# A change to a kernel

A Trainium2 kernel in raw Bass. Each change is traced through the code before it is run; then its result is given, and at the end why.

## The inputs

From the reference program:

~~~python
D_MODEL = 1024
BATCH = 1
SEQ = 256
DEPTH = 1
MEM_LEN = 256
EPS = 1e-6
LRU_WIDTH = 512
LRU_BLOCKS = 8
LRU_BLOCK = LRU_WIDTH // LRU_BLOCKS
CONV_WIDTH = 4
LRU_C = 8.0
MLA_HEADS = 8
QK_NOPE = 64
QK_ROPE = 32
QK_HEAD = QK_NOPE + QK_ROPE
V_DIM = 64
Q_LORA = 256
KV_LORA = 128
MLA_WIDTH = MLA_HEADS * V_DIM
ROPE_THETA = 10000.0
Q_BLOCK = 128
MIX_WIDTH = LRU_WIDTH + MLA_WIDTH
OFF_Y = LRU_WIDTH
OFF_CQ = 2 * LRU_WIDTH
OFF_CKV = OFF_CQ + Q_LORA
OFF_KR = OFF_CKV + KV_LORA
IN_COLS = OFF_KR + QK_ROPE
MEM_HEADS = 4
MEM_HEAD_DIM = 128
MEM_WIDTH = MEM_HEADS * MEM_HEAD_DIM
D_FF = 2816
FFN_CONV = 3
DEPTH_2 = 2
HEAD_DIM = 64
N_ATTN_HEADS = D_MODEL // HEAD_DIM
N_DIFF_HEADS = N_ATTN_HEADS // 4
DIL_GROUPS = ((128, 1), (512, 4), (2048, 16))
HEADS_PER_DIL = (N_ATTN_HEADS - N_DIFF_HEADS) // len(DIL_GROUPS)
N_DIL_HEADS = HEADS_PER_DIL * len(DIL_GROUPS)
DIL_WIDTH = N_DIL_HEADS * HEAD_DIM
DIFF_QK_DIM = HEAD_DIM // 2
DIFF_V_WIDTH = N_DIFF_HEADS * HEAD_DIM
def setup_inputs(seed=0):
    out = dict(first_inputs(seed))
    for name, value in second_inputs(seed + 1).items():
        if name != "x":
            out[name + "_2"] = value
    return out
def setup_inputs(seed=0):
    import zlib
    import numpy as np
    out = dict(_drawn_inputs(seed))
    spreads = {}
    factors = {'lru_b_a': 8.0,
     'lru_b_i': 8.0,
     'mem_attn_norm': 6.776,
     'mem_norm': 3.802,
     'mem_q_norm': 3.429,
     'mem_k_norm': 3.421,
     'ffn_conv_b': 3.707,
     'attn_norm_2': 2.848,
     'dil_q_gain_2': 8.0,
     'dil_k_gain_2': 8.0,
     'diff_q_gain_2': 8.0,
     'diff_k_gain_2': 5.434,
     'diff_lambda_q2_2': 6.539,
     'diff_lambda_k2_2': 2.824,
     'diff_out_gain_2': 24.886,
     'hgrn_norm_2': 33.785,
     'hgrn_out_gain_2': 109.476,
     'ffn_norm_2': 8.0,
     'moe_norm_2': 7.232}
    for name, (base, spread) in spreads.items():
        noise = np.random.default_rng([zlib.crc32(name.encode()), seed]).standard_normal(out[name].shape)
        drawn = base * np.exp(spread * noise) if base else spread * noise
        out[name] = __import__('jax').numpy.asarray(drawn.astype(out[name].dtype))
    for name, factor in factors.items():
        out[name] = (out[name] * factor).astype(out[name].dtype)
    return out
~~~

## The kernel

This version passes the check below. Parts that the changes do not touch are left out, as marked.

~~~python
import math
import numpy as np
import concourse.bass as bass
from concourse import mybir
F32 = mybir.dt.float32
I32 = mybir.dt.int32
U32 = mybir.dt.uint32
ALU = mybir.AluOpType
ACT = mybir.ActivationFunctionType
AX = mybir.AxisListType.X
P = 128
S = 256
WORK = 13312
TT = S // P
D = 1024
KD = D // P
EPS = 1e-6
HALF = 512
UNIT = 2048
RAW = 7
SPLIT = 3
LRU_W = 512
LC = LRU_W // P
Q_LORA, KV_LORA, ROPE = 256, 128, 32
HEADS, NOPE, QK, VD = 8, 64, 96, 64
TAIL = Q_LORA + KV_LORA + ROPE
D_FF = 2816
FT = D_FF // P
# ... lines 29 to 32 left out
NE, FE = 8, 3584
ECH = FE // HALF
E_UNITS = 6 * ECH
# ... lines 36 to 43 left out
CONST, N_CONST = offsets([("ident", P), ("ones", P), ("inv_freq", ROPE // 2), ("reset", S),
                          ("chunk_causal", P), ("tie", NE * NE), ("slot", P), ("before", P), ("dist", 4 * (P + S))])
COLS, N_COLS = offsets([("attn_norm", KD), ("mem_attn_norm", KD), ("mem_norm", KD), ("ffn_norm", KD),
                        ("attn_norm_2", KD), ("ffn_norm_2", KD), ("hgrn_norm_2", KD), ("moe_norm_2", KD),
                        ("q_a_norm", 2), ("kv_a_norm", 1), ("lru_out_norm", LC), ("mla_out_norm", LC),
                        ("mem_q_norm", 1), ("mem_k_norm", 1), ("lru_conv_w", 8 * LC), ("lru_conv_b", 2 * LC),
# ... lines 50 to 56 stand in the diff
F32R = mybir.dt.float32r
UNITS_AT, N_FIXED = offsets([("w_in", 4), ("w_in_tail", 2), ("w_uq", 1), ("w_ukv", 1), ("w_out", 4), ("w_mem_kv", 4),
                             ("w_mem_q", 2), ("w_mem_o", 2), ("w_up", FT), ("w_down", FT // 2), ("attn_w_in", 12),
                             ("attn_w_out", 4), ("ffn_gate_up", FT), ("ffn_w_down", FT // 2), ("hgrn_w_in", 16),
                             ("hgrn_w_out", 4)])
N_UNITS = N_FIXED + NE * E_UNITS
FIRST_RAW = N_FIXED % RAW
assert E_UNITS % RAW == 0 and E_UNITS % SPLIT == 0
EXPERT_ORDER = []
for _c in range(ECH + 1):
    if _c < ECH:
        EXPERT_ORDER += [("gate", _c, 0), ("gate", _c, 1), ("up", _c, 0), ("up", _c, 1)]
    if _c > 0:
        EXPERT_ORDER += [("down", _c - 1, 0), ("down", _c - 1, 1)]
UNIT_OF = {u: j for j, u in enumerate(EXPERT_ORDER)}
DIL_SLOPES = [2.0 ** (-8.0 * (h + 1) / 16) for h in range(16)]
NORMS = ["attn_norm", "mem_attn_norm", "mem_norm", "ffn_norm", "attn_norm_2", "ffn_norm_2", "hgrn_norm_2", "moe_norm_2"]
def build(nc, units_d, consts_d, cols_d, rows_d, moe_gain_d, lru_w_d, x_d, mem_d, pos_d, out_d):
# ... lines 75 to 77 left out
    wh = sb("wh", [SPLIT, UNIT], F32R)
    wl = sb("wl", [SPLIT, UNIT], F32R)
# ... lines 80 to 85 left out
    junk = sb("junk", [HALF])
# ... lines 87 to 90 left out
    small = sb("small", [416])
# ... lines 92 to 95 left out
    ps = nc.alloc_psum_tensor("ps", [P, 8, HALF], F32)
# ... lines 97 to 101 left out
    def area(at, *shape, of=None):
        n = int(np.prod(shape))
        assert at + n <= WORK
        v = (work if of is None else of)[:, at:at + n]
        if len(shape) == 2:
            v = v.rearrange("p (a b) -> p a b", a=shape[0])
        if len(shape) == 3:
            v = v.rearrange("p (a b c) -> p a b c", a=shape[0], b=shape[1])
        return v
    def const(name, n, at=0):
        return consts[:, CONST[name] + at:CONST[name] + at + n]
    def col(name, c, n=1):
        return cols[:, COLS[name] + c:COLS[name] + c + n]
    def row(name, n):
        return rows[:, ROWS[name]:ROWS[name] + n]
# ... lines 117 to 136 left out
    def sem(name):
        shared = place.get(name, (name, 0))[0]
        if shared not in sems:
            sems[shared] = nc.alloc_semaphore(shared)
        return sems[shared]
    def reached(name, value):
        return sem(name), value + place.get(name, (name, 0))[1]
# ... lines 144 to 147 left out
    tail = area(0, TT, TAIL)
# ... lines 149 to 154 left out
    z = xrp.rearrange("p a b -> p (a b)")[:, 0:1024].rearrange("p (a b) -> p a b", a=4)
    root = [hP[:, 4 * d:4 * d + 4, :] for d in range(2)]
    mq = area(832, 2 * HEADS, QK)
    mk = area(2368, 2 * HEADS, QK)
# ... lines 159 to 165 stand in the diff
    lru_w = area(11264, 16, P)
    mem = area(0, TT, D)
    memTh, memTl = area(2048, KD, S, of=work_r), area(10240, KD, S, of=work_r)
    eq, ek, ev = area(4096, TT, HALF), area(5120, TT, HALF), area(6144, TT, HALF)
# ... lines 170 to 184 left out
    state = junk[:, 0:512].rearrange("p (h v) -> p h v", h=4)
# ... lines 186 to 195 left out
    Gw = junk[:, 0:256].rearrange("p (t s) -> p t s", t=TT)
# ... lines 197 to 250 left out
    warm = tiny(1)
    mla_gain = tiny(2)
    sp = {k: tiny(8) for k in ("a", "b", "c", "s", "s2", "p", "out")}
# ... lines 254 to 259 stand in the diff
    attn_ms, attn_std = junk[:, 128:208], junk[:, 208:288]
    rh, rl = sb("rh", [KD * NE], F32R), sb("rl", [KD * NE], F32R)
    alpha = sb("alpha", [2, 24])
    rt = junk[:, 324:404].rearrange("p (i t e) -> p i t e", i=5, t=TT)
    rcmp = [area(12288 + 128 * i, TT * NE * NE) for i in range(2)]
    gates = junk[:, 256:290].rearrange("p (e t) -> p e t", t=TT)
    slots = junk[:, 290:324].rearrange("p (e t) -> p e t", t=TT)
# ... lines 267 to 272 left out
    def counted(ins, name, by=1):
# ... lines 274 to 276 left out
    def _(pe):
        def unit(n):
            pe.wait_ge(sem("lo_made"), n + 1)
            return wh[:, n % SPLIT, :], wl[:, n % SPLIT, :]
        def release(n, name):
            released[n] = reached(name, counts[name])
        def split_product(out, terms, first=True, last=True, ready=None):
            for j, (sh, sl, mh, ml) in enumerate(terms):
# ... lines 285 to 375 left out
        def transposes(stage, blocks, banks, evacuated):
            for g in range(0, len(blocks), 4):
                b = banks[(g // 4) % len(banks)]
                if g // 4 >= len(banks):
                    pe.wait_ge(*reached(evacuated, g // 4 - len(banks) + 1))
                for j, src in enumerate(blocks[g:g + 4]):
                    w = src.shape[-1]
                    ins = nc.tensor.transpose(ps[0:w, b, j * P:(j + 1) * P], src, ident)
                counted(ins, stage)
# ... lines 385 to 420 left out
        w = unit(UNITS_AT["w_ukv"])
        pe.wait_ge(*reached("lru_done", 1))
        for t in range(TT):
            for h in range(2):
                ts, hs = slice(t * P, (t + 1) * P), slice(h * HALF, (h + 1) * HALF)
# ... lines 426 to 434 stand in the diff
        transposes("mla_oT_ps", [xn[:, t, c * P:(c + 1) * P] for c in range(LC) for t in range(TT)], [0, 1], "")
        pe.wait_ge(*reached("mla_oT", LC))
        pe.wait_ge(*reached("lru_outT", 1))
# ... lines 438 to 499 left out
        for half in range(2):
# ... lines 501 to 556 left out
        before = const("before", P)
# ... lines 558 to 562 left out
        pe.sem_inc(sem("unit_used"), 3)
# ... lines 564 to 574 left out
        def experts(first, last):
            with nc.tensor.Fori(first, last) as e:
                def unit_of(what):
                    j = UNIT_OF[what]
                    pe.wait_ge(sem("lo_made"), e * E_UNITS + (N_FIXED + j + 1))
# ... lines 580 to 582 left out
                for c in range(ECH + 1):
                    b = 2 * (c % 2)
                    if c < ECH:
                        if c == 0:
                            pe.wait_ge(sem("bank7_free"), e * 3 + 2)
                        pe.wait_ge(sem("hidden"), e * ECH + (c + 1))
# ... lines 589 to 605 left out
                    if c > 0:
# ... lines 607 to 613 left out
                        pe.wait_ge(sem("expert_hid"), e * ECH + d + 1)
# ... lines 615 to 633 left out
        def transposed(e, c):
            pe.wait_ge(sem("hidden"), e * ECH + (c + 3))
            if c == 0:
                pe.wait_ge(sem("out_added"), (e + 1) * 4)
            else:
                pe.wait_ge(sem("expert_hid"), e * ECH + c)
# ... lines 640 to 664 left out
                sp_.dma_start(rows[:], rows_d.partition_broadcast(P)).then_inc(sem("late_params"), 16)
                sp_.dma_start(consts[:, small_consts:], consts_d[:, small_consts:]).then_inc(sem("late_params"), 16)
# ... lines 667 to 691 left out
    def _(act):
        A = nc.scalar.activation
        made = [0]
        def hi_to(m):
            for n in range(made[0], m):
                act.wait_ge(raw_loaded[n % RAW], 16 * (n // RAW + 1))
                if n >= SPLIT:
                    act.wait_ge(*released[n - SPLIT])
                A(wh[:, n % SPLIT, :], raw[:, n % RAW, :], ACT.Copy).then_inc(sem("hi_made"), 1)
            made[0] = max(made[0], m)
        def norm(name, ahead):
# ... lines 703 to 710 left out
            for t in range(TT):
                if name in NORM_NEEDS:
                    act.wait_ge(*reached("x_ready", NORM_NEEDS[name] - (2 if t == 0 else 0)))
                A(xn[:, t, :], src[:, t, :], ACT.Square, accum_out=ssq[:, 2 * i + t:2 * i + t + 1]).then_inc(sem("norm_ssq"), 1)
# ... lines 715 to 719 left out
            dst = memTh if name == "mem_norm" else hTh
            for c in range(KD):
                act.wait_ge(*reached("norm_transposed", 4 * i + c // 2 + 1))
                A(dst[:, c, :], ps[:, c // 2, (c % 2) * S:(c % 2 + 1) * S], ACT.Identity,
                  scale=col(name, c)).then_inc(sem("norm_hi"), 1)
            hi_to(ahead)
        def sqrt_of(dst, src, ready, done):
            act.wait_ge(*reached(ready, 1))
            A(dst, src, ACT.Sqrt).then_inc(sem(done), 1)
        def attention(stage):
# ... lines 730 to 732 left out
            for i in range(n + 1):
# ... lines 734 to 743 left out
                if j >= 0:
# ... lines 745 to 748 left out
                    A(a["pT"][j % 2][:, 0:u["nk"]], ps[:, 2 + j % 2, 0:u["nk"]], ACT.Copy).then_inc(sem(stage + "_att_probsT"), 1)
        def oT_high(stage, groups):
            for g in range(groups):
                act.wait_ge(*reached(stage + "_oT_ps", g + 1))
                A(hTh[:, 2 * g:2 * g + 2, :], ps[:, g, :].rearrange("p (a b) -> p a b", a=2),
                  ACT.Copy).then_inc(sem(stage + "_oT_hi"), 1)
        norm("attn_norm", 3)
        act.wait_ge(*reached("lam_abs", 1))
        A(sp["b"], sp["a"], ACT.Exp, scale=-1.0).then_inc(sem("lam_exp"), 1)
        for j in range(2 * LC):
            act.wait_ge(*reached("lru_in", j + 1))
            c = j % LC
            dst = xrp[:, c, 3:3 + S] if j < LC else yg[:, c, :]
            A(dst, ps[:, (4 + j) % 8, 0:S], ACT.Copy).then_inc(sem("lru_in_copied"), 1)
            if j % 2 == 1:
                hi_to(j // 2 + 4)
        for t in range(TT):
            act.wait_ge(*tile_of("tail", t))
            A(tail[:, t, :], ps[:, 4 + t, 0:TAIL], ACT.Copy).then_inc(sem("tail_copied"), 1)
        hi_to(UNITS_AT["w_ukv"] + 2)
        for d in range(2):
            for c in range(LC):
                act.wait_ge(*reached("lru_gates", d * LC + c + 1))
                A(ra[d][:, c, :], ps[:, d * 4 + c, 0:S], ACT.Sigmoid, bias=col("lru_b_a", d * LC + c))
                A(ri[d][:, c, :], ps[:, d * 4 + c, S:2 * S], ACT.Sigmoid,
                  bias=col("lru_b_i", d * LC + c)).then_inc(sem("lru_sigmoid"), 1)
        act.wait_ge(*reached("gelu_z", 1))
        A(z, z, ACT.Sigmoid, scale=2.0 * math.sqrt(2.0 / math.pi)).then_inc(sem("gelu_sig"), 1)
        act.wait_ge(*reached("softplus", 1))
        act.wait_ge(*reached("lru_sigmoid", 8))
        for d in range(2):
            for c in range(LC):
                s = sp["out"][:, d * LC + c:d * LC + c + 1]
                A(th[d][:, c, :], ra[d][:, c, :], ACT.Tanh, scale=s).then_inc(sem("lru_tanh"), 1)
        act.wait_ge(*reached("lru_tanh", 8))
        for d in range(2):
            A(root[d], th[d][:], ACT.Ln, scale=-1.0, bias=ones[:, 0:1]).then_inc(sem("lru_ln"), 1)
        for d in range(2):
            act.wait_ge(*reached("lru_ln", d + 1))
            A(root[d], root[d], ACT.Exp, scale=-0.5).then_inc(sem("lru_root"), 1)
        for d in range(2):
            for c in range(LC):
                s = sp["out"][:, d * LC + c:d * LC + c + 1]
                A(ra[d][:, c, :], ra[d][:, c, :], ACT.Exp, scale=s).then_inc(sem("lru_a"), 1)
        for d in range(2):
            act.wait_ge(*reached("lru_ln", 2))
            A(th[d][:], th[d][:], ACT.Sqrt, scale=-2.0).then_inc(sem("lru_mult"), 1)
        act.wait_ge(*reached("lru_gated", 1))
        A(th[0][:], ri[0][:], ACT.Square).then_inc(sem("lru_sq"), 1)
        sqrt_of(ri[1][:, 0, :], ri[1][:, 1, :], "lru_ms", "lru_std")
        for j, (t, a, b) in enumerate(((0, 0, 256), (1, 0, 256), (0, 256, 384), (1, 256, 384))):
# ... lines 800 to 804 left out
            A(junk[:, 0:b - a], tail[:, t, a:b], ACT.Square, accum_out=lat["ssq"][:, j:j + 1]).then_inc(sem("latent_ssq"), 1)
        sqrt_of(lat["std"], lat["ms"], "latent_ms", "latent_std")
        act.wait_ge(*reached("lru_scaled", LC))
        A(hTh[:, 0:LC, :], th[0][:], ACT.Copy).then_inc(sem("lru_hi"), 1)
        act.wait_ge(*reached("latent_transposed", 1))
        for c in range(3):
            g = col("q_a_norm", c) if c < 2 else col("kv_a_norm", 0)
# ... lines 812 to 817 stand in the diff
                  ps[:, 4 + 2 * t + h, 0:384].rearrange("p (a b) -> p a b", a=4), ACT.Copy).then_inc(sem("mla_q_copied"), 1)
        for t in range(TT):
            for h in range(2):
                act.wait_ge(*reached("mla_kv", 2 * t + h + 1))
                kv = ps[:, 2 * t + h, :].rearrange("p (a b) -> p a b", a=4)
# ... lines 823 to 839 stand in the diff
            if t == 0:
                act.wait_ge(*reached("latent_ssq", 4))
            else:
                act.wait_ge(*reached("mla_ssq", 1))
            A(junk[:, 0:HALF], mo[:, t, :], ACT.Square, accum_out=osq["ssq"][:, t:t + 1]).then_inc(sem("mla_ssq"), 1)
        sqrt_of(osq["std"], osq["ms"], "mla_ms", "mla_std")
        for c in range(LC):
            act.wait_ge(*reached("mla_oT_ps", c // 2 + 1))
            A(hTh[:, LC + c, :], ps[:, c // 2, (c % 2) * S:(c % 2) * S + S], ACT.Identity,
              scale=col("mla_out_norm", c)).then_inc(sem("mla_oT_hi"), 1)
        hi_to(UNITS_AT["w_mem_kv"] + 2)
# ... lines 851 to 854 left out
        for j in range(6):
            if j % 2 == 0:
                hi_to(UNITS_AT["w_mem_kv"] + j + 4)
            act.wait_ge(*tile_of("mem_in", j))
            dst = (ek, ev, eq)[j // 2]
            A(dst[:, j % 2, :], ps[:, j, :], ACT.Copy).then_inc(sem("mem_in_copied"), 1)
            if j % 2 == 1:
                hi_to(UNITS_AT["w_mem_kv"] + j + 4)
        for i in range(2):
            act.wait_ge(*reached("mem_head_ms", i + 1))
            A(heads_st[1][:, 32 + 8 * i:40 + 8 * i], heads_st[0][:, 32 + 8 * i:40 + 8 * i],
              ACT.Sqrt).then_inc(sem("mem_head_std"), 1)
        for j in range(8):
            act.wait_ge(*reached("mem_qkT_ps", j // 2 + 1))
            h = j % 4
            A((eqT if j < 4 else ekT)[:, h, :], ps[:, j // 2, (j % 2) * S:(j % 2) * S + S], ACT.Identity,
              scale=col("mem_q_norm" if j < 4 else "mem_k_norm", 0)).then_inc(sem("mem_qkT"), 1)
# ... lines 872 to 875 left out
        for f in range(FT + 2):
            if f < FT:
# ... lines 878 to 880 left out
                for i in range(2):
                    c = f + i * FT
                    ins = A(cv[f % 4][i], ps[:, f % 4, i * S:(i + 1) * S], ACT.Identity,
                            scale=col("ffn_conv_w", 2 * FT + c), bias=col("ffn_conv_b", c))
# ... lines 885 to 890 left out
            if f >= 2:
                j = f - 2
                act.wait_ge(*reached("ffn_product", j + 1))
                A(hidh[:, j, :], sg[j % 4], ACT.Copy).then_inc(sem("ffn_hid_hi"), 1)
# ... lines 895 to 897 left out
        for j in range(6):
            hi_to(UNITS_AT["attn_w_in"] + 2 * j + 4)
            for t in range(TT):
                act.wait_ge(*tile_of("attn_in", 2 * j + t))
                for dst, a, b in pieces:
                    lo, hi = max(a, j * HALF), min(b, (j + 1) * HALF)
# ... lines 904 to 913 left out
        for g in range(8):
            act.wait_ge(*reached("attn_qkT_ps", g + 1))
            dst = [dqT, dqT, dqT, dkT, dkT, dkT, fqT, fkT][g]
            c = 2 * (g % 3) if g < 6 else 0
            gain = ("dil_q_gain_2", "dil_k_gain_2")[g // 3] if g < 6 else ("diff_q_gain_2", "diff_k_gain_2")[g - 6]
            A(dst[:, c:c + 2, :], ps[:, g, :].rearrange("p (a b) -> p a b", a=2), ACT.Identity,
              scale=col(gain, 0)).then_inc(sem("attn_qkT"), 1)
# ... lines 921 to 924 left out
        A(heads_st[1][:, 48:56], heads_st[0][:, 48:56], ACT.Sqrt).then_inc(sem("diff_std"), 1)
# ... lines 926 to 928 left out
        for f in range(FT + 1):
# ... lines 930 to 933 left out
            if f >= 1:
                j = f - 1
                act.wait_ge(*reached("ffn2_gated_read", j + 1))
                A(hidh[:, j, :], sg[j % 4], ACT.Copy).then_inc(sem("ffn2_hid_hi"), 1)
        hi_to(UNITS_AT["hgrn_w_in"] + 2)
        A(rh[:], col("moe_w_router_2", 0, KD * NE), ACT.Copy).then_inc(sem("router_hi"), 1)
        act.wait_ge(*reached("lb_diff", 1))
        A(lbs["lb"], lbs["d"], ACT.Sigmoid)
        A(lbs["one_minus"], lbs["d"], ACT.Sigmoid, scale=-1.0).then_inc(sem("lb"), 1)
        norm("hgrn_norm_2", UNITS_AT["hgrn_w_in"] + 3)
        for g in range(24):
# ... lines 945 to 949 left out
            elif g < 16:
                A(gB[:, g - 8, :], ps[:, g % 8, 0:S], ACT.Sigmoid)
                A(gk[:, g - 8, :], ps[:, g % 8, 0:S], ACT.Sigmoid, scale=-1.0).then_inc(sem("hgrn_in_read"), 1)
            elif g < 20:
                A(gv[:, g % 2, ((g - 16) // 2) * HALF:((g - 16) // 2 + 1) * HALF], ps[:, g % 8, :],
                  ACT.Copy).then_inc(sem("hgrn_in_read"), 1)
# ... lines 956 to 962 left out
        for half in range(2):
# ... lines 964 to 968 left out
            A(gK[:], gD[:], ACT.Exp, scale=-1.0).then_inc(sem("hgrn_eq"), 1)
# ... lines 970 to 974 left out
            for b in range(2):
# ... lines 976 to 978 left out
                A(kstT[:, 2 * b:2 * b + 2, :], ps[:, 1 + b, :].rearrange("p (a c) -> p a c", a=2),
                  ACT.Copy).then_inc(sem("hgrn_keysT_copied"), 1)
            for b in range(2):
                act.wait_ge(*reached("hgrn_o", 16 * (half + 1)))
                for t in range(TT):
                    dst = xn[:, t, (4 * half + 2 * b) * P:(4 * half + 2 * b + 2) * P].rearrange("p (a v) -> p a v", a=2)
# ... lines 985 to 988 left out
        A(heads_st[1][:, 0:16], heads_st[0][:, 0:16], ACT.Sqrt).then_inc(sem("hgrn_std"), 1)
        oT_high("hgrn", 4)
        hi_to(N_FIXED + 2)
        act.wait_ge(*reached("x_ready", X_AFTER["hgrn"]))
        act.dma_start(moe_gain, moe_gain_d.partition_broadcast(P)).then_inc(sem("moe_gain"), 16)
        norm("moe_norm_2", N_FIXED + SPLIT)
        for i in range(2):
            act.wait_ge(sem("tokens_left"), i + 1)
            A(parts[i][:], xn[:], ACT.Copy).then_inc(sem("tokens_part"), 1)
# ... lines 998 to 1000 left out
        def tokens_high(q, e):
            act.wait_ge(sem("bank7_full"), e * 3 + q + 1)
            A(xeh[:, 4 * q:4 * q + 4, :], ps[:, 7, :].rearrange("p (a b) -> p a b", a=4), ACT.Copy).then_inc(sem("tokens_hi"), 1)
        def experts(first, last):
            with nc.scalar.Fori(first, last) as e:
                def hi(j):
                    n = N_FIXED + j
                    act.wait_ge(raw_loaded[n % RAW], e * (16 * E_UNITS // RAW) + 16 * (n // RAW + 1))
                    act.wait_ge(sem("unit_used"), e * E_UNITS + (j + 1))
                    A(wh[:, n % SPLIT, :], raw[:, n % RAW, :], ACT.Copy).then_inc(sem("hi_made"), 1)
                def hidden_high(c):
                    act.wait_ge(sem("hidden_transposed"), e * ECH + c + 1)
                    A(ehh[c % 2][:], ps[:, 6, :].rearrange("p (a b) -> p a b", a=4), ACT.Copy).then_inc(sem("hidden_hi"), 1)
                for q, (what, c, half) in enumerate(EXPERT_ORDER):
                    if what == "up" and half == 1:
                        act.wait_ge(sem("unit_used"), e * E_UNITS + (q + 1 + SPLIT))
                        act.wait_ge(sem("hidden"), e * ECH + (c + 2))
                        A(esg, ps[:, 2 * (c % 2), :], ACT.Sigmoid).then_inc(sem("sigmoid"), 1)
                    if what == "down" and c == ECH - 2 and half == 0:
                        act.wait_ge(sem("bank7_full"), e * 3 + 3)
                        A(GT[:], ps[:, 7, 0:2 * P].rearrange("p (a b) -> p a b", a=2), ACT.Copy).then_inc(sem("bank7_free"), 1)
# ... lines 1022 to 1033 stand in the diff
        experts(0, NE)
        with nc.scalar.If(nc.scalar.value_load(over[0:1, 0:1], min_val=0, max_val=1)):
            experts(NE, 2 * NE)
    @block.vector
    def _(dve):
        V = nc.vector
        steps = [0]
        def step(ins):
            ins.then_inc(sem("vector_step"), 1)
            steps[0] += 1
            dve.wait_ge(*reached("vector_step", steps[0]))
# ... lines 1045 to 1047 left out
        def lo_to(m):
            for n in range(made[0], m):
                dve.wait_ge(sem("hi_made"), n + 1)
                V.tensor_tensor(wl[:, n % SPLIT, :], raw[:, n % RAW, :], wh[:, n % SPLIT, :].bitcast(F32),
                                ALU.subtract).then_inc(sem("lo_made"), 1)
            made[0] = max(made[0], m)
# ... lines 1054 to 1058 left out
        def norm(name, ahead):
# ... lines 1060 to 1062 left out
            V.tensor_scalar(msum[:, 2 * i:2 * i + 2], ssq[:, 2 * i:2 * i + 2], 1.0 / D, EPS, ALU.mult,
                            ALU.add).then_inc(sem("norm_ms"), 1)
            dve.wait_ge(*reached("norm_std", i + 1))
            step(V.reciprocal(rstd[:, 2 * i:2 * i + 2], std[:, 2 * i:2 * i + 2]))
# ... lines 1067 to 1089 left out
        def attention(stage):
# ... lines 1091 to 1093 left out
            for i in range(n + 2):
                if i < n:
# ... lines 1096 to 1099 left out
                    if u["dist"] is None:
                        V.reduce_max(nm, src, AX, negate=True).then_inc(sem(stage + "_att_max"), 1)
                    else:
# ... lines 1103 to 1107 left out
                        V.reduce_max(nm, s, AX, negate=True).then_inc(sem(stage + "_att_max"), 1)
# ... lines 1109 to 1129 left out
        def head_norm(buf, n, w, scratch, ms, stdv, inv, ready, std_sem, std_n, gain, scale):
            sq = scratch[:, 0:n * w].rearrange("p (a b) -> p a b", a=n)
            step(V.tensor_tensor(sq, buf, buf, ALU.mult))
            step(V.tensor_reduce(ms, sq, AX, ALU.add))
            V.tensor_scalar(ms, ms, 1.0 / (w * scale * scale), EPS / (scale * scale), ALU.mult,
                            ALU.add).then_inc(sem(ready), 1)
            dve.wait_ge(*reached(std_sem, std_n))
            step(V.reciprocal(inv, stdv))
            step(V.tensor_tensor(buf, buf, inv.unsqueeze(2).to_broadcast([P, n, w]), ALU.mult))
            if gain is not None:
                step(V.tensor_tensor(buf, buf, gain.unsqueeze(1).to_broadcast([P, n, w]), ALU.mult))
# ... lines 1141 to 1156 left out
        step(V.scalar_tensor_tensor(out=sp["p"], in0=sp["p"], scalar=1.0, in1=sp["s"], op0=ALU.add, op1=ALU.mult))
        step(V.tensor_scalar(sp["c"], sp["c"], 0.0, -8.0, ALU.max, ALU.mult))
        V.scalar_tensor_tensor(out=sp["out"], in0=sp["p"], scalar=-16.0, in1=sp["c"], op0=ALU.mult,
                               op1=ALU.add).then_inc(sem("softplus"), 1)
# ... lines 1161 to 1201 left out
        V.tensor_scalar(ri[1][:, 1, :], ps[:, 0, 0:S], 1.0 / LRU_W, EPS, ALU.mult, ALU.add).then_inc(sem("lru_ms"), 1)
        dve.wait_ge(*reached("lru_std", 1))
        ins = V.reciprocal(ri[1][:, 2, :], ri[1][:, 0, :])
# ... lines 1205 to 1211 left out
        step(V.tensor_scalar(lat["ms"][:, 2:4], lat["ssq"][:, 2:4], 1.0 / KV_LORA, EPS, ALU.mult, ALU.add))
        V.sem_inc(sem("latent_ms"), 1)
        dve.wait_ge(*reached("latent_std", 1))
        step(V.reciprocal(lat["r"], lat["std"]))
        for j, (t, a, b) in enumerate(((0, 0, 256), (1, 0, 256), (0, 256, 384), (1, 256, 384))):
            V.tensor_scalar(cn[:, t, a:b], tail[:, t, a:b], lat["r"][:, j:j + 1], None, ALU.mult).then_inc(sem("latent_normed"), 1)
# ... lines 1218 to 1220 left out
        for c in range(3):
            g = col("q_a_norm", c) if c < 2 else col("kv_a_norm", 0)
# ... lines 1223 to 1227 left out
        for t in range(TT):
            ins = V.tensor_scalar(rope["ang"][:, t, :], const("inv_freq", ROPE // 2), posf[:, t:t + 1], None, ALU.mult)
        step(ins)
        turn = 2.0 * math.pi
        c1 = float(np.float32(np.round(turn * 256) / 256))
        c2 = float(np.float32(np.round((turn - c1) * 2 ** 20) / 2 ** 20))
        c3 = float(np.float32(turn - c1 - c2))
        near = 1.5 * 2.0 ** 23
        def reduced(dst, src):
            step(V.tensor_scalar(rope["k"][:], src, 1.0 / turn, near, ALU.mult, ALU.add))
            step(V.tensor_scalar(rope["k"][:], rope["k"][:], near, None, ALU.subtract))
            for n, cc in enumerate((c1, c2, c3)):
                step(V.scalar_tensor_tensor(out=dst, in0=rope["k"][:], scalar=-cc, in1=(src if n == 0 else dst),
                                            op0=ALU.mult, op1=ALU.add))
            step(V.tensor_scalar(dst, dst, math.pi * (1 - 1e-7), -math.pi * (1 - 1e-7), ALU.min, ALU.max))
        reduced(rope["r"][:], rope["ang"][:])
        V.sem_inc(sem("rope_angle"), 1)
# ... lines 1245 to 1276 stand in the diff
        dve.wait_ge(*reached("mla_std", 1))
        step(V.reciprocal(osq["r"], osq["std"]))
        for t in range(TT):
            V.tensor_scalar(xn[:, t, 0:HALF], mo[:, t, :], osq["r"][:, t:t + 1], None, ALU.mult).then_inc(sem("mla_normed"), 1)
        for c in range(LC):
            dve.wait_ge(*reached("mla_oT_hi", 2 * (c // 2) + 2))
            V.scalar_tensor_tensor(out=hTl[:, LC + c, :], in0=ps[:, c // 2, (c % 2) * S:(c % 2) * S + S],
                                   scalar=col("mla_out_norm", c), in1=hTh[:, LC + c, :].bitcast(F32), op0=ALU.mult,
# ... lines 1285 to 1288 left out
        lo_to(UNITS_AT["w_mem_o"] + 3)
        dve.wait_ge(*reached("mem_in_copied", 6))
        for i, (m, scale) in enumerate(((eq, P ** -0.5), (ek, 1.0))):
            st = [h[:, 32 + 8 * i:40 + 8 * i] for h in heads_st]
            head_norm(m[:].rearrange("p t (h c) -> p (t h) c", h=MEM_HEADS), 8, P, esq[:].rearrange("p a b -> p (a b)"),
                      st[0], st[1], st[2], "mem_head_ms", "mem_head_std", i + 1, None, scale)
            V.sem_inc(sem("mem_heads_normed"), 1)
# ... lines 1296 to 1302 left out
        for f in range(FT + 2):
            if f < FT:
                dve.wait_ge(*reached("ffn_centre", f + 1))
                lo_to(UNITS_AT["w_up"] + f + 4)
# ... lines 1307 to 1327 left out
        def head_squares(i, ready):
            m, h, w, o, scale = lists[i]
            n = TT * h
            buf = m[:].rearrange("p t (h c) -> p (t h) c", h=h)
            sq = dsq[:, 0:n * w].rearrange("p (a b) -> p a b", a=n)
# ... lines 1333 to 1337 left out
        def head_scale(i):
            m, h, w, o, scale = lists[i]
# ... lines 1340 to 1348 left out
        for i in range(2):
            step(V.tensor_tensor(junk[:, 0:32], row(f"diff_lambda_q{i + 1}_2", 32), row(f"diff_lambda_k{i + 1}_2", 32), ALU.mult))
            V.tensor_reduce(lam4[:, i:i + 1], junk[:, 0:32], AX, ALU.add).then_inc(sem("lam_dots"), 1)
# ... lines 1352 to 1374 left out
        V.tensor_tensor(al, a2[:, 0:1].to_broadcast([P, 3, 8]), nm, ALU.subtract).then_inc(sem("alpha_diff"), 1)
# ... lines 1376 to 1389 left out
        st = [h[:, 48:56] for h in heads_st]
        step(V.tensor_reduce(st[0], dsq[:, 0:512].rearrange("p (a b) -> p a b", a=8), AX, ALU.add))
        k2 = (1.0 - LAM_INIT) ** 2
        V.tensor_scalar(st[0], st[0], 1.0 / (64 * k2), EPS / k2, ALU.mult, ALU.add).then_inc(sem("diff_ms"), 1)
# ... lines 1394 to 1413 left out
        V.tensor_tensor(rl[:], col("moe_w_router_2", 0, KD * NE), rh[:].bitcast(F32), ALU.subtract).then_inc(sem("router_lo"), 1)
# ... lines 1415 to 1430 left out
        V.sem_inc(sem("hgrn_forget"), 1)
# ... lines 1432 to 1441 left out
        for half in range(2):
# ... lines 1443 to 1482 left out
        st = [h[:, 0:16] for h in heads_st]
        step(V.tensor_reduce(st[0], sqg, AX, ALU.add))
        V.tensor_scalar(st[0], st[0], 1.0 / P, EPS, ALU.mult, ALU.add).then_inc(sem("hgrn_ms"), 1)
# ... lines 1486 to 1496 left out
        V.tensor_tensor(xn[:], xn[:], moe_gain.unsqueeze(1).to_broadcast([P, TT, D]), ALU.mult).then_inc(sem("tokens_left"), 1)
        L, rank, s1, s2, tmp = (rt[:, i] for i in range(5))
# ... lines 1499 to 1510 left out
        V.sem_inc(sem("selected"), 1)
# ... lines 1512 to 1534 left out
        step(V.scalar_tensor_tensor(out=tmp, in0=tmp, scalar=1.0, in1=sel, op0=ALU.add, op1=ALU.mult))
# ... lines 1536 to 1542 left out
        V.sem_inc(sem("routed"), 1)
# ... lines 1544 to 1547 left out
        V.sem_inc(sem("hidden"), 2)
        V.sem_inc(sem("out_added"), 4)
        V.sem_inc(sem("y_copied"), 2)
        choose(0)
        def tokens_low(q, e):
            dve.wait_ge(sem("tokens_hi"), e * 2 + q + 1)
            V.tensor_tensor(xel[:, 4 * q:4 * q + 4, :], ps[:, 7, :].rearrange("p (a b) -> p a b", a=4),
                            xeh[:, 4 * q:4 * q + 4, :].bitcast(F32), ALU.subtract).then_inc(sem("bank7_free"), 1)
        for q in range(2):
            tokens_low(q, 0)
        def experts(first, last):
            with nc.vector.Fori(first, last) as e:
                def lo(j):
                    n = N_FIXED + j
                    dve.wait_ge(sem("hi_made"), e * E_UNITS + (n + 1))
                    V.tensor_tensor(wl[:, n % SPLIT, :], raw[:, n % RAW, :], wh[:, n % SPLIT, :].bitcast(F32),
                                    ALU.subtract).then_inc(sem("lo_made"), 1)
                def hidden_low(c):
                    dve.wait_ge(sem("hidden_hi"), e * ECH + c + 1)
                    V.tensor_tensor(ehl[c % 2][:], ps[:, 6, :].rearrange("p (a b) -> p a b", a=4),
                                    ehh[c % 2][:].bitcast(F32), ALU.subtract).then_inc(sem("expert_hid"), 1)
                for q, (what, c, half) in enumerate(EXPERT_ORDER):
                    if what == "up" and half == 1:
                        dve.wait_ge(sem("sigmoid"), e * ECH + c + 1)
                        if c >= 2:
                            dve.wait_ge(sem("hidden_transposed"), e * ECH + (c - 1))
# ... lines 1574 to 1580 stand in the diff
                    if q == 12:
                        dve.wait_ge(sem("bank7_full"), e * 3 + 2)
                        for t in range(TT):
                            ins = V.tensor_scalar(Gw[:, t, :], slot, slots[:, bass.ds(e, 1), t], gates[:, bass.ds(e, 1), t],
# ... lines 1585 to 1596 stand in the diff
                    xs = x[:, i // 2, (i % 2) * HALF:(i % 2 + 1) * HALF]
                    V.tensor_tensor(xs, ps[:, (6, 7, 2, 3)[i], :], xs, ALU.add).then_inc(sem("out_added"), 1)
                lo(E_UNITS - 1 + SPLIT)
        experts(0, NE)
# ... lines 1601 to 1604 left out
        V.sem_inc(sem("x_final"), 4)
    block_cm.__exit__(None, None, None)
def constants():
    c = np.zeros((P, N_CONST), np.float32)
    def put(name, v):
        v = np.asarray(v, np.float32).reshape(P, -1)
        c[:, CONST[name]:CONST[name] + v.shape[1]] = v
    p = np.arange(P)
    put("ident", np.eye(P))
    put("ones", np.ones((P, P)))
    put("inv_freq", np.broadcast_to(10000.0 ** (-np.arange(0, ROPE, 2) / ROPE), (P, ROPE // 2)))
    put("reset", np.broadcast_to(np.arange(S) % CHUNK != 0, (P, S)))
    put("chunk_causal", (p[:, None] % CHUNK) <= (p[None, :] % CHUNK))
    put("slot", np.broadcast_to(p, (P, P)))
    put("before", p[:, None] < p[None, :])
    put("tie", np.broadcast_to((np.arange(NE)[None, :] < np.arange(NE)[:, None]).reshape(1, -1), (P, NE * NE)))
    dist = []
    for window, dilation in ((128, 1), (512, 4), (2048, 16), (S, 1)):
        for t in range(TT):
            gap = (t * P + p)[:, None] - np.arange(P * (t + 1))[None, :]
            dist.append(np.where((gap >= 0) & (gap % dilation == 0) & (gap <= window), gap, FAR))
    put("dist", np.concatenate(dist, axis=1))
    return c
def by_feature(v, n):
    return np.moveaxis(np.asarray(v, np.float32).reshape(-1, n, P), 2, 0).reshape(P, -1)
def k_tiles(w):
    k, n = w.shape
    return w.reshape(k // P, P, n).transpose(1, 0, 2).reshape(P, -1)
def lay_out(a):
    f = {k: np.asarray(v) for k, v in a.items()}
    cols = np.zeros((P, N_COLS), np.float32)
    for name in COLS:
        v = f[name]
# ... lines 1638 to 1643 stand in the diff
            m = by_feature(v, n)
        cols[:, COLS[name]:COLS[name] + m.shape[1]] = m
    rows = np.zeros((1, N_ROWS), np.float32)
    for name in ROWS:
        rows[0, ROWS[name]:ROWS[name] + f[name].size] = f[name].reshape(-1)
    units = np.zeros((N_UNITS, P, UNIT), np.float32)
# ... lines 1650 to 1666 left out
    put(U["w_ukv"], k_tiles(f["w_ukv"][0]))
# ... lines 1668 to 1685 left out
        for j, (what, c, half) in enumerate(EXPERT_ORDER):
# ... lines 1687 to 1717 left out
~~~

## The check

Each version is built for the chip and then run in the instruction-level simulator with its race detector on. The run must end, and the outputs must be finite and agree with the reference within bounds. A version can fail by a data race, a semaphore race, a deadlock, NaN or inf, wrong values, a read of memory that it has not written, or a refusal by the build. The simulator fills memory that was never written with NaN and refuses most reads of bytes that still belong to an earlier tile.

## Change 1, to the kernel above

~~~diff
--- before.py
+++ after.py
@@ -50,7 +50,7 @@
                         ("lru_b_a", 2 * LC), ("lru_b_i", 2 * LC), ("lru_lambda", 2 * LC),
                         ("ffn_conv_w", 3 * 2 * FT), ("ffn_conv_b", 2 * FT), ("hgrn_lb_logits_2", 2 * HG_HEADS),
                         ("moe_w_router_2", KD * NE), ("dil_q_gain_2", 1), ("dil_k_gain_2", 1), ("diff_q_gain_2", 1),
-                        ("diff_k_gain_2", 1)])
+                        ("diff_k_gain_2", 1), ("mla_q_norm", 1), ("mla_k_norm", 1)])
 ROWS, N_ROWS = offsets([("mla_q_norm", QK), ("mla_k_norm", QK), ("diff_lambda_q1_2", 32),
                         ("diff_lambda_k1_2", 32), ("diff_lambda_q2_2", 32), ("diff_lambda_k2_2", 32),
                         ("diff_out_gain_2", 64), ("hgrn_out_gain_2", 128)])
@@ -159,7 +159,7 @@
     mv = area(3904, TT, HEADS * VD)
     mqT = area(4928, HEADS, S)
     mkT = area(6976, HEADS, S)
-    msq = area(4928, 2 * HEADS, QK)
+    msq, msk = area(4928, 2 * HEADS, QK), area(6976, 2 * HEADS, QK)
     mo = area(9024, TT, HEADS * VD)
     cn = area(11616, TT, 384)
     cTh, cTl = area(10080, 3, S, of=work_r), area(10848, 3, S, of=work_r)
@@ -254,6 +254,8 @@
     lat = {k: tiny(4) for k in ("ssq", "ms", "std", "r")}
     osq = {k: tiny(2) for k in ("ssq", "ms", "std", "r")}
     heads_st = [sb(f"heads_st{i}", [64]) for i in range(3)]
+    turn_by = [[[junk[:, 256 + 32 * (4 * i + 2 * half + k):288 + 32 * (4 * i + 2 * half + k)].rearrange("p (t c) -> p t c", t=TT)
+                 for k in range(2)] for half in range(2)] for i in range(2)]
     rope = {k: area(13120 + 32 * i, TT, ROPE // 2) for i, k in enumerate(("ang", "k", "r", "sin", "cos", "tmp"))}
     lbs = {k: tiny(8) for k in ("d", "lb", "one_minus")}
     dec = tiny(32)
@@ -426,9 +428,10 @@
                 counted(split_product(ps[:, 2 * t + h, :], [(cTh[:, 2, ts], cTl[:, 2, ts], w[0][:, hs], w[1][:, hs])]),
                         "mla_kv")
         release(UNITS_AT["w_ukv"], "mla_kv")
-        pe.wait_ge(*reached("mla_rotated", 2))
-        transposes("mla_qkT_ps", [m[:, t * HEADS + h, :] for m in (mq, mk) for h in range(HEADS) for t in range(TT)],
-                   range(8), "mla_qkT")
+        for i, m in enumerate((mq, mk)):
+            pe.wait_ge(*reached("mla_rotated", i + 1))
+            transposes("mla_qkT_ps", [m[:, t * HEADS + h, :] for h in range(HEADS) for t in range(TT)],
+                       range(4 * i, 4 * i + 4), "")
         pe.wait_ge(*reached("mla_qkT", 8))
         attention("mla")
         pe.wait_ge(*reached("mla_normed", TT))
@@ -812,6 +815,9 @@
             A(cTh[:, c, :], ps[:, 1 + c // 2, (c % 2) * S:(c % 2) * S + S], ACT.Identity,
               scale=g).then_inc(sem("latent_hi"), 1)
         for t in range(TT):
+            A(mk[:, t * HEADS:(t + 1) * HEADS, NOPE:QK], tail[:, t, 384:416].unsqueeze(1).to_broadcast([P, HEADS, ROPE]),
+              ACT.Copy)
+        for t in range(TT):
             for h in range(2):
                 act.wait_ge(*reached("mla_q", 2 * t + h + 1))
                 A(mq[:, t * HEADS + 4 * h:t * HEADS + 4 * h + 4, :],
@@ -823,17 +829,22 @@
                 A(mk[:, t * HEADS + 4 * h:t * HEADS + 4 * h + 4, 0:NOPE], kv[:, :, 0:NOPE], ACT.Copy)
                 A(mv[:, t, h * 256:(h + 1) * 256].rearrange("p (a b) -> p a b", a=4), kv[:, :, NOPE:NOPE + VD],
                   ACT.Copy).then_inc(sem("mla_kv_copied"), 1)
-        hi_to(UNITS_AT["w_ukv"] + 4)
+        act.wait_ge(*reached("mla_q_copied", 4))
+        A(msq[:], mq[:], ACT.Square).then_inc(sem("mla_squares"), 1)
+        act.wait_ge(*reached("mla_kv_copied", 4))
+        A(msk[:], mk[:], ACT.Square).then_inc(sem("mla_squares"), 1)
         act.wait_ge(*reached("rope_angle", 2))
         A(rope["sin"][:], rope["r"][:], ACT.Sin)
         A(rope["cos"][:], rope["ang"][:], ACT.Sin).then_inc(sem("rope_table"), 1)
         for i in range(2):
             act.wait_ge(*reached("mla_head_ms", i + 1))
             A(heads_st[1][:, 16 * i:16 * i + 16], heads_st[0][:, 16 * i:16 * i + 16], ACT.Sqrt).then_inc(sem("mla_head_std"), 1)
+        hi_to(UNITS_AT["w_ukv"] + 4)
         for g in range(8):
             act.wait_ge(*reached("mla_qkT_ps", g + 1))
             dst = (mqT if g < 4 else mkT)[0:QK, 2 * (g % 4):2 * (g % 4) + 2, :]
-            A(dst, ps[0:QK, g, :].rearrange("p (a b) -> p a b", a=2), ACT.Copy).then_inc(sem("mla_qkT"), 1)
+            A(dst, ps[0:QK, g, :].rearrange("p (a b) -> p a b", a=2), ACT.Identity,
+              scale=mla_gain[0:QK, g // 4:g // 4 + 1]).then_inc(sem("mla_qkT"), 1)
         attention("mla")
         for t in range(TT):
             act.wait_ge(*reached("mla_att_out", 16))
@@ -1022,12 +1033,13 @@
                     if q == E_UNITS - 1:
                         act.wait_ge(sem("unit_used"), e * E_UNITS + (E_UNITS + SPLIT))
                         A(y_e[:, 0:HALF], ps[:, 4, :], ACT.Copy).then_inc(sem("y_copied"), 1)
+                    if what == "down" and c == ECH - 2 and half == 1:
+                        tokens_high(0, e + 1)
+                        hidden_high(ECH - 1)
                     hi(q + SPLIT)
                     if what == "gate" and half == 1 and c > 0:
                         hidden_high(c - 1)
                     if what == "down" and c == ECH - 2 and half == 1:
-                        tokens_high(0, e + 1)
-                        hidden_high(ECH - 1)
                         tokens_high(1, e + 1)
         for q in range(2):
             tokens_high(q, 0)
@@ -1245,32 +1257,43 @@
         step(V.tensor_scalar(rope["tmp"][:], rope["r"][:], math.pi / 2, None, ALU.add))
         reduced(rope["ang"][:], rope["tmp"][:])
         V.sem_inc(sem("rope_angle"), 1)
-        dve.wait_ge(*reached("mla_q_copied", 4))
         dve.wait_ge(*reached("late_params", 32))
-        dve.wait_ge(*reached("mla_kv_copied", 4))
-        lo_to(UNITS_AT["w_ukv"] + 4)
-        for t in range(TT):
-            ins = V.tensor_copy(mk[:, t * HEADS:(t + 1) * HEADS, NOPE:QK],
-                                tail[:, t, 384:416].unsqueeze(1).to_broadcast([P, HEADS, ROPE]))
+        V.memset(mla_gain[:], 1.0)
+        for i, name in enumerate(("mla_q_norm", "mla_k_norm")):
+            ins = V.tensor_copy(mla_gain[0:NOPE, i:i + 1], col(name, 0)[0:NOPE])
         step(ins)
-        msq_flat = msq[:].rearrange("p a b -> p (a b)")
-        for i, (m, gain, scale) in enumerate(((mq, "mla_q_norm", QK ** -0.5), (mk, "mla_k_norm", 1.0))):
+        H2 = ROPE // 2
+        dve.wait_ge(*reached("rope_table", 1))
+        for i, name in enumerate(("mla_q_norm", "mla_k_norm")):
+            for half in range(2):
+                g = row(name, QK)[:, NOPE + half * H2:NOPE + (half + 1) * H2].unsqueeze(1).to_broadcast([P, TT, H2])
+                V.tensor_tensor(turn_by[i][half][0], rope["cos"][:], g, ALU.mult)
+                ins = V.tensor_tensor(turn_by[i][half][1], rope["sin"][:], g, ALU.mult)
+        step(ins)
+        for i, (m, sq, scale) in enumerate(((mq, msq, QK ** -0.5), (mk, msk, 1.0))):
             st = [h[:, 16 * i:16 * i + 16] for h in heads_st]
-            head_norm(m, 16, QK, msq_flat, st[0], st[1], st[2], "mla_head_ms", "mla_head_std", i + 1, row(gain, QK), scale)
-            dve.wait_ge(*reached("rope_table", 1))
-            H2 = ROPE // 2
+            dve.wait_ge(*reached("mla_squares", i + 1))
+            step(V.tensor_reduce(st[0], sq[:], AX, ALU.add))
+            V.tensor_scalar(st[0], st[0], 1.0 / (QK * scale * scale), EPS / (scale * scale), ALU.mult,
+                            ALU.add).then_inc(sem("mla_head_ms"), 1)
+        for i, (m, sq) in enumerate(((mq, msq), (mk, msk))):
+            st = [h[:, 16 * i:16 * i + 16] for h in heads_st]
+            dve.wait_ge(*reached("mla_head_std", i + 1))
+            step(V.reciprocal(st[2], st[1]))
+            step(V.tensor_tensor(m[:], m[:], st[2].unsqueeze(2).to_broadcast([P, 2 * HEADS, QK]), ALU.mult))
             m4 = m.rearrange("p (t h) c -> p t h c", t=TT)
             t1, t2 = m4[:, :, :, NOPE:NOPE + H2], m4[:, :, :, NOPE + H2:QK]
-            cosb = rope["cos"][:].unsqueeze(2).to_broadcast([P, TT, HEADS, H2])
-            sinb = rope["sin"][:].unsqueeze(2).to_broadcast([P, TT, HEADS, H2])
-            tmp = [msq_flat[:, 256 * j:256 * j + 256].rearrange("p (t h c) -> p t h c", t=TT, h=HEADS) for j in range(4)]
-            V.tensor_tensor(tmp[0], t1, cosb, ALU.mult)
-            V.tensor_tensor(tmp[1], t2, sinb, ALU.mult)
-            V.tensor_tensor(tmp[2], t1, sinb, ALU.mult)
-            step(V.tensor_tensor(tmp[3], t2, cosb, ALU.mult))
+            flat = sq[:].rearrange("p a b -> p (a b)")
+            tmp = [flat[:, 256 * j:256 * j + 256].rearrange("p (t h c) -> p t h c", t=TT, h=HEADS) for j in range(4)]
+            (cos1, sin1), (cos2, sin2) = [[v.unsqueeze(2).to_broadcast([P, TT, HEADS, H2]) for v in pair]
+                                          for pair in turn_by[i]]
+            V.tensor_tensor(tmp[0], t1, cos1, ALU.mult)
+            V.tensor_tensor(tmp[1], t2, sin2, ALU.mult)
+            V.tensor_tensor(tmp[2], t1, sin1, ALU.mult)
+            step(V.tensor_tensor(tmp[3], t2, cos2, ALU.mult))
             V.tensor_tensor(t1, tmp[0], tmp[1], ALU.subtract)
-            step(V.tensor_tensor(t2, tmp[2], tmp[3], ALU.add))
-            V.sem_inc(sem("mla_rotated"), 1)
+            V.tensor_tensor(t2, tmp[2], tmp[3], ALU.add).then_inc(sem("mla_rotated"), 1)
+        lo_to(UNITS_AT["w_ukv"] + 4)
         attention("mla")
         dve.wait_ge(*reached("mla_ssq", TT))
         V.tensor_scalar(osq["ms"], osq["ssq"], 1.0 / HALF, EPS, ALU.mult, ALU.add).then_inc(sem("mla_ms"), 1)
@@ -1574,7 +1597,11 @@
                         V.tensor_tensor(eh[c % 2], esg, ps[:, 2 * (c % 2), :], ALU.mult).then_inc(sem("silu"), 1)
                         dve.wait_ge(sem("silu"), e * ECH + c + 1)
                         V.tensor_tensor(eh[c % 2], eh[c % 2], ps[:, 2 * (c % 2) + 1, :], ALU.mult).then_inc(sem("hidden"), 1)
-                    if q < E_UNITS - 1:
+                    if what == "down" and c == ECH - 2 and half == 1:
+                        tokens_low(0, e + 1)
+                        hidden_low(ECH - 1)
+                        tokens_low(1, e + 1)
+                    if q < E_UNITS - 2:
                         lo(q + SPLIT)
                     if what == "gate" and half == 1 and c > 0:
                         hidden_low(c - 1)
@@ -1585,12 +1612,9 @@
                                                   ALU.is_equal, ALU.mult)
                         ins.then_inc(sem("weighted"), 1)
                         choose(e + 1)
-                    if what == "down" and c == ECH - 2 and half == 1:
-                        tokens_low(0, e + 1)
-                        hidden_low(ECH - 1)
-                        tokens_low(1, e + 1)
                 dve.wait_ge(sem("unit_used"), e * E_UNITS + (E_UNITS + SPLIT))
                 V.tensor_copy(y_e[:, HALF:D], ps[:, 5, :]).then_inc(sem("y_copied"), 1)
+                lo(E_UNITS - 2 + SPLIT)
                 dve.wait_ge(sem("out_added"), (e + 1) * 4)
                 for i in range(4):
                     dve.wait_ge(sem("out_change"), e * 4 + (i + 1))
@@ -1638,6 +1662,8 @@
         n = {"ffn_conv_w": 2 * FT, "ffn_conv_b": 2 * FT}.get(name, max(1, v.shape[-1] // P))
         if name in ("dil_q_gain_2", "dil_k_gain_2", "diff_q_gain_2", "diff_k_gain_2"):
             m = np.tile(v.reshape(-1), P // v.size)[:, None]
+        elif name in ("mla_q_norm", "mla_k_norm"):
+            m = np.pad(v.reshape(-1), (0, P - v.size))[:, None]
         elif name == "moe_w_router_2":
             m = k_tiles(v[0])
         else:
~~~

### Trace

1. The hunks in order.
 - COLS gains `mla_q_norm` and `mla_k_norm`, one column each.
 - `msk` is new: `area(6976, 16, 96)`, words 6976 to 8512.
 - `turn_by` adds eight 32-word views of `junk`, words 256 to 512.
 - PE: two transpose calls, banks 0-3 and then 4-7, each behind `mla_rotated`.
 - ACT: rope columns of `mk` are copied early; squares go into `msq` and `msk`; `hi_to` moves later; the transposed copy gains a scale `mla_gain`.
 - ACT experts: `tokens_high(0)` and `hidden_high(6)` come before `hi(42)`.
 - DVE: `mla_gain`, the turn tables, a split head norm, and `lo_to` later.
 - DVE experts: the token and hidden lows come before `lo(42)`, and `lo(43)` moves behind the `y_e` copy.
 - `lay_out` pads the two gains to 128 rows.

2. Gain columns. The vector has 96 values, and `np.pad(..., (0, 32))` gives [128,1]. The width of one agrees with COLS. Rows 0 to 63 are read by `col(name, 0)[0:NOPE]`. The shapes agree.

3. `turn_by`. The last view, i=1, half=1, k=1, starts at 256+32*7=480 and ends at 512. The printed latent squares write `junk[:, 0:b-a]`, at most 0:256, so they are disjoint. The later `junk[:, 0:HALF]` square follows the attention, hence both rotations. The views hold.

4. Arithmetic. `turn_by[i][0]` is (cos·g1, sin·g1) and `[1]` is (cos·g2, sin·g2). The results are t1·g1·cos − t2·g2·sin and t1·g1·sin + t2·g2·cos, which is the gain followed by the rotation. Rope rows 64 to 95 of `mla_gain` are 1 and the first 64 carry the gain, so no gain is applied twice. Eps still carries 1/scale². The values agree with the old form.

5. PSUM in the transposes. 16 blocks give g=0,4,8,12, so g//4 is 0 to 3 against four banks and the empty semaphore name is never reached. Could PE write banks 0-3 while ACT still reads kv there? `mla_rotated` 1 needs `mla_head_std` 1, issued by ACT after its `mla_kv_copied` 4 wait. That closes it. Banks 4-7 were emptied by the four q copies before the q square.

6. SBUF reuse. `mqT` is 4928 to 6976 and covers `msq`; the first ACT copy needs `mla_rotated` 1, after the last read of the q temporaries. `mkT` starts at 6976 and covers `msk`; its copies g=4 to 7 need `mla_rotated` 2. Both are ordered. ACT reads `mla_gain` after `mla_qkT_ps`, behind the DVE step.

7. The early copy of the rope columns writes `mk` (2368 to 3904) behind the latent copies. Previously every `mk` write came after `mla_kv`, which PE starts after `lru_done`. Does an LRU buffer in those words still have a reader on DVE? The areas of `th`, `ra` and `hP` are in left-out lines, as is the increment of `lru_done`. This remains open and carries a little weight.

8. `hi_to` and `lo_to`. The q and k chain needs none of units w_ukv+2 and +3. ACT reaches `hi_to` after both square roots, and DVE reaches `lo_to` after both rotations. No cycle forms.

9. Experts: E_UNITS is 42, and the moved branch is q=39. ACT runs `tokens_high(0)`, `hidden_high(6)`, `hi(42)`, `tokens_high(1)`. `hi(42)` needs `unit_used` e*42+43, that is unit 39 consumed. Low parts 39, 40 and 41 were made at q=36, 37 and 38, so PE is fed. DVE's `tokens_low(1)` waits for ACT, which waits only for unit 39. Unit 42 belongs to the next expert, so PE needs none of the moved parts for this one. No cycle shows.

10. Tail of the expert. The loop now makes lows up to q=39, `lo(42)`. `lo(43)` follows the y copy and `lo(44)` stays last: three lows, in order, none missing or doubled. `wh` slot 43%3 is rewritten only by `hi(46)`, after unit 43 is used, hence after its low. The counts match.

11. Writes inside the new gain setup:
`V.memset(mla_gain[:], 1.0)` writes 128 partitions by 2 words. `V.tensor_copy(mla_gain[0:NOPE, i:i + 1], ...)` writes partitions 0 to 63, columns 0 and 1. Does any wait stand between them? The memset has neither `step` nor `then_inc`, and the first wait is the `step(ins)` after both copies. The bytes of partitions 0-63 are written twice by DVE with no semaphore between.

12. Does queue order suffice? The Trainium skill's VectorE page says the DRAIN is a start-to-start gap, not a visibility fence, and that it does not make a same-engine read-after-write safe; its measured cases are reads after writes. The kernel itself treats overwriting this way: in the MLA output square, t=1 rewrites `junk[:, 0:HALF]` and waits for `mla_ssq` 1, though its accumulator column differs and nothing reads `junk`. At t=0 it waits for `latent_ssq` 4, again only for the overwrite. Those waits have no purpose unless two writes of one engine need an order. The new pair has none.

13. Neighbouring accesses. The turn-table products write disjoint views, and one `step` covers them before use. In the rotation, `t1` and `t2` overwrite columns that stepped operations have read. The rope copy and the nope copies of `mk` touch different columns. Only `mla_gain` is doubly written without a wait.

14. Weighing. Deadlock, bank and value suspicions close. The unsynchronised double write of `mla_gain` is present on every run, and the early `mk` write adds an unresolved possibility of the same kind. The forecast is a data race reported at `mla_gain`, with some doubt whether the detector counts two in-order writes of one engine.

Verdict before the run: it fails with a data race (chance of passing: 30 in 100).

### Result

The version failed with a data race.

~~~text
RaceCondition: Single-core race (core 0)
WRITE(small) without proper synchronization with prior op WRITE(small) which is DVE instruction #126, but this WRITE is only synchronized with DVE instructions through #125.
Prior Instruction I-10013 : DVE Memset wait:S[late_params]>=32 out=[dt.float32@small_set+265:[[416, 128], [1, 2]]] mode=Const constant=1065353216 
Current Instruction I-10014 : DVE TensorCopy out=[dt.float32@small_set+265:[[416, 64], [1, 1]]] in=[dt.float32@cols_set+401:[[403, 64], [1, 1]]] 
~~~

## Trying a fix

Step 11 found this fault: the prior op, DVE #126, is the memset of `mla_gain`, two words at offset 265 on 128 partitions. The current TensorCopy rewrites the first word on 64 partitions but is synchronized only through #125. The repair must wait for the memset before either copy.

~~~diff
--- before.py
+++ after.py
@@ -1259,5 +1259,5 @@
         V.sem_inc(sem("rope_angle"), 1)
         dve.wait_ge(*reached("late_params", 32))
-        V.memset(mla_gain[:], 1.0)
+        step(V.memset(mla_gain[:], 1.0))
         for i, name in enumerate(("mla_q_norm", "mla_k_norm")):
             ins = V.tensor_copy(mla_gain[0:NOPE, i:i + 1], col(name, 0)[0:NOPE])
~~~

`step` attaches an increment to the memset and waits for it, so both copies start after its write. They fill different columns and need no order between them; the existing `step(ins)` covers them. The added step is counted by `steps`, so later `vector_step` waits stay matched. The remaining risk is a fault hidden behind this one, chiefly the early rope copy into `mk` over LRU words; the expert reordering shows no cycle. Chance of passing: 82 in 100.

The patched version passed the check.

The run confirms that `step` on the memset orders it before both copies, a cure that gives up only queueing the copies behind it without a wait; the patched version was not run on a chip. The passing run also reported no race on the early `mk` copy. The forecast's "LRU words" was a guess, since those areas stand in left-out lines. The printed code shows no second place to mend.

## Why change 1 failed

The race detector requires a completion wait or an explicit drain between two overlapping VectorE writes such as these; the message shows that this pair lacked such synchronization. Before the change, `mla_gain` was not filled in any printed line. The Trainium skill's VectorE page says that DRAIN is no fence for a same-engine read-after-write, and its measured cases are stale reads. Whether a chip would leave 1.0 in place of a gain is unsettled.

The trace in hindsight. Steps 11 and 12 decided it, and step 12 rightly kept the skill's measurements apart as reads after writes. Its words "nothing reads `junk`" are too broad: the `turn_by` views lie in `junk`, and VectorE reads them in the rotations, though those reads come before the MLA output squares.

One number is false. Step 10 says "`wh` slot 43%3", which is 1, but slots are indexed `n % SPLIT` with n = N_FIXED + j. N_FIXED adds up to 122, so the slot is 165 % 3 = 0. The conclusion stands, because unit 46 shares that slot. Step 9 says that ACT "waits only for unit 39"; the printed `tokens_high` and `hidden_high` also wait for `bank7_full` and `hidden_transposed`. Its words "PE needs none of the moved parts for this one" hold for unit 42 but not for `hidden_low(6)`, which moved too: its `expert_hid` increment is the one that PE's printed wait `e * ECH + d + 1` counts for the last chunk of this expert. The patched version keeps this order and ran to the end, so no deadlock arose there.

Step 7's doubt about the early `mk` write rested on left-out lines. It is settled for the simulator, because the patched version keeps that write. Step 14's doubt, whether the detector counts two in-order writes of one engine, is settled by the message.

To carry over. When two VectorE instructions write some of the same bytes, as a default fill and a partial overwrite do, check that a completion wait or an explicit drain stands between them, since this race detector does not accept queue order for the pair.
